# A change to a kernel

A Trainium2 kernel in raw Bass. Each change is traced through the code before it is run; then its result is given, and at the end why.

## The inputs

From the reference program:

~~~python
D_MODEL = 1024
BATCH = 1
SEQ = 512
DEPTH = 1
D_MIX = D_MODEL
CONV_CH = D_MIX // 2
CONV_WIDTH = 31
FOX_HEADS = 8
FOX_HEAD_DIM = 64
FOX_WIDTH = FOX_HEADS * FOX_HEAD_DIM
Q_BLOCK = 128
N_MEM = 256
MEM_HEADS = 4
MEM_HEAD_DIM = 128
MEM_INNER = MEM_HEADS * MEM_HEAD_DIM
D_FF = 4 * D_MODEL
EPS = 1e-6
NEG_INF = -1e30
IN_COLS = 2 * CONV_CH + 3 * FOX_WIDTH + FOX_HEADS
DEPTH_2 = 2
N_MIXERS = 2
N_MLA_LAYERS = (DEPTH_2 + 1) // N_MIXERS
N_HYENA_LAYERS = DEPTH_2 // N_MIXERS
MLA_HEADS = 8
QK_NOPE_DIM = 128
QK_ROPE_DIM = 64
V_HEAD_DIM = 128
Q_LORA_RANK = 384
KV_LORA_RANK = 256
MLA_IN_DIM = Q_LORA_RANK + KV_LORA_RANK + QK_ROPE_DIM
ROPE_THETA = 10000.0
HYENA_ORDER = 2
HYENA_EMB_DIM = 33
HYENA_FILTER_WIDTH = 64
HYENA_FAST_DECAY = 0.3
HYENA_SLOW_DECAY = 1.5
HYENA_TARGET = 1e-2
SHORT_CONV_WIDTH = 3
D_FF_2 = 2816
FFN_CONV_WIDTH = 3
NORM_EPS = 1e-5
RMS_EPS = 1e-6
DEEPNORM_ALPHA = (2.0 * DEPTH_2) ** 0.25
DEEPNORM_BETA = (8.0 * DEPTH_2) ** -0.25
def setup_inputs(seed=0):
    out = dict(first_inputs(seed))
    for name, value in second_inputs(seed + 1).items():
        if name != "x":
            out[name + "_2"] = value
    return out
def setup_inputs(seed=0):
    import zlib
    import numpy as np
    out = dict(_drawn_inputs(seed))
    spreads = {}
    factors = {'mla_g_q_2': 8.0,
     'mla_g_kv_2': 8.0,
     'hy_freq_2': 4.566,
     'hy_d_bias_2': 4.884,
     'ln1_b_2': 2.675}
    for name, (base, spread) in spreads.items():
        noise = np.random.default_rng([zlib.crc32(name.encode()), seed]).standard_normal(out[name].shape)
        drawn = base * np.exp(spread * noise) if base else spread * noise
        out[name] = __import__('jax').numpy.asarray(drawn.astype(out[name].dtype))
    for name, factor in factors.items():
        out[name] = (out[name] * factor).astype(out[name].dtype)
    return out
~~~

## The kernel

This version passes the check below. Parts that the changes do not touch are left out, as marked.

~~~python
from contextlib import ExitStack
import numpy as np
import concourse.bass as bass
from concourse import mybir
F = mybir.dt.float32
R = mybir.dt.float32r
I32 = mybir.dt.int32
ALU = mybir.AluOpType
ACT = mybir.ActivationFunctionType
AX = mybir.AxisListType.X
S = 512
D = 1024
ALPHA = float(np.float32((2.0 * 2) ** 0.25))
MAGIC = 12582912.0
TWO_PI = 6.283185307179586
# ... lines 16 to 21 stand in the diff
MLA_SCALE = float(192.0 ** -0.5)
ROOT_D = 1.0 / 32
# ... lines 24 to 31 left out
POFF, _at = {}, 0
for _n, _w in PCOLS:
    POFF[_n] = _at
# ... lines 35 to 43 stand in the diff
    *[("w_mq", i, 2048) for i in range(2)], *[("w_mo", i, 2048) for i in range(2)],
# ... lines 45 to 52 left out
for _o in range(2):
    CHUNKS += [("dft_z", 0, 2048), ("dft_i", 0, 2048)]
CHUNKS += [("hy_o", i, 2048) for i in range(4)]
CHUNKS += [("up2_1", i, 2048) for i in range(22)] + [("down2_1", i, 2048) for i in range(11)]
CH = {}
# ... lines 58 to 64 stand in the diff
        return self
QUIET = Quiet()
class Values:
# ... lines 68 to 71 left out
    def up(self, sem, *names, by=1):
        n = self.count[id(sem)] = self.count.get(id(sem), 0) + by
        for name in names:
            self.value[name] = (sem, n)
        return sem, by
    def now(self, sem):
        return sem, self.count.get(id(sem), 0)
    def at(self, *name):
        if not self.final:
            return None, 0
        return self.value[name]
class Lane:
    def __init__(self, eng):
        self.eng, self.passed = eng, {}
    def wait_ge(self, sem, value):
        if self.eng is None or self.passed.get(id(sem), 0) >= value:
            return
        self.eng.wait_ge(sem, value)
        self.passed[id(sem)] = value
# ... lines 91 to 96 left out
    def mm3(self, out, lh, ll, rh, rl, start, stop, shared=False):
        self.mm(out, ll, rh, start, False, shared)
        self.mm(out, lh, rl, False, False, shared)
        return self.mm(out, lh, rh, False, stop, shared)
    def turn(self, out, src, ident):
        return QUIET if self.eng is None else self.eng.transpose(out, src, ident)
    def act(self, out, src, fn, scale=1.0, bias=0.0, total=None):
        if self.eng is None:
            return QUIET
        if total is not None:
            return self.eng.activation(out, src, fn, bias=bias, scale=scale, accum_out=total)
        if fn == ACT.Copy:
            return self.eng.activation(out, src, fn, scale=scale)
        return self.eng.activation(out, src, fn, scale=scale, bias=bias)
    def copy(self, out, src, scale=1.0):
        return self.act(out, src, ACT.Copy, scale)
    def tt(self, out, a, b, op):
        return QUIET if self.eng is None else self.eng.tensor_tensor(out, a, b, op)
    def ts(self, out, a, s1, s2, o1, o2=None):
        if self.eng is None:
            return QUIET
        if s2 is None:
            return self.eng.tensor_scalar(out, a, s1, None, o1)
        return self.eng.tensor_scalar(out, a, s1, s2, o1, o2)
    def stt(self, out, a, s, b, o1, o2):
        if self.eng is None:
            return QUIET
        return self.eng.scalar_tensor_tensor(out=out, in0=a, scalar=s, in1=b, op0=o1, op1=o2)
    def low(self, out, src, high):
        return self.tt(out, src, high.bitcast(F), ALU.subtract)
# ... lines 127 to 132 left out
    def cast(self, out, src):
        return QUIET if self.eng is None else self.eng.tensor_copy(out, src)
    def dma(self, dst, src):
        return QUIET if self.eng is None else self.eng.dma_start(dst, src)
class Ring:
    def __init__(self, n):
        self.n, self.order, self.slot, self.before = n, [], {}, {}
# ... lines 140 to 142 left out
        self.before[name] = self.order[k - self.n] if k >= self.n else None
# ... lines 144 to 195 left out
def build(nc, t):
    es = ExitStack()
    BASE = 16512
    def sb(name, kb, shape, dt=F):
        return nc.alloc_sbuf_tensor_at(name, shape, dt, offset=BASE + int(kb * 1024))
    def sem(name):
        return es.enter_context(nc.semaphore(name))
    with es:
        psum = [es.enter_context(nc.psum_tensor(f"ps{i}", [128, 512], F)) for i in range(8)]
        acc, act_tile, dve_tile, pool_tile = sem("acc"), sem("act_tile"), sem("dve_tile"), sem("pool_tile")
        w_high, w_low, w_low2 = sem("w_high"), sem("w_low"), sem("w_low2")
        w_land = [sem(f"w_land{i}") for i in range(2)]
        kd_stored = [sem(f"kd_stored{i}") for i in range(16)]
# ... lines 209 to 215 stand in the diff
        V = Values()
        up, at, now = V.up, V.at, V.now
        ring = temporaries()
        bank_of, earlier = {}, {}
        X = sb("X", 0, [128, 8, 512])
# ... lines 221 to 223 left out
        PAR = sb("PAR", 72, [128, NPC])
        IDT = sb("IDT", 75, [128, 128])
        ONE = sb("ONE", 75.5, [128, 128])
        IDR = sb("IDR", 76, [128, 128], R)
        MKR = sb("MKR", 76.5, [128, 128], R)
        SM = sb("SM", 77, [128, 256])
        TMP = [sb(f"TMP{i}", 78 + 2 * i, [128, 512]) for i in range(6)]
        RS, DG = TMP[4], TMP[5]
        A = 90
        FW = sb("FW", A, [64, 4096])
        WPH = sb("WPH", A + 16, [64, 2048], R)
        WPL = sb("WPL", A + 24, [64, 2048], R)
        HPH = sb("HPH", A + 32, [128, 2, 4, 1024], R)
        HPL = sb("HPL", A + 64, [128, 2, 4, 1024], R)
# ... lines 238 to 244 stand in the diff
        QH = sb("QH", A + 32, [128, 4, 512], R)
# ... lines 246 to 325 left out
        def par(name, i=0, p=slice(0, 128)):
            c = POFF[name] + i
            return PAR[p, c:c + 1]
        def bank(*group):
            return psum[bank_of[group]]
        def tmp(*name):
            return TMP[ring.slot[name]]
        def blk(i):
            return slice(128 * i, 128 * i + 128)
# ... lines 335 to 341 stand in the diff
        def turned(j):
            return slice((0, 512, 896)[j], (512, 896, 1280)[j])
        def tensor_program(pe):
            turn, held, tenant, begun = [0], set(), [None] * 8, set()
            def open_bank(*group, hold=False):
# ... lines 347 to 366 left out
            def chunk(n):
                pe.wait_ge(*at("w_high", n))
                pe.wait_ge(*at("w_low", n))
                if n in SHARED:
                    pe.wait_ge(*at("w_low2", n))
                return WH[n % 2], WL[n % 2]
# ... lines 373 to 399 left out
            def gemm(group, chunks, KT, MT, operand, need, after=None, between=None, base=0, head=True):
                def step(ps, m, k, wh, wl):
                    col = (k * MT + m) * 128
                    pe.wait_ge(*at(*need(k)))
                    return pe.mm3(ps[:], wh[:, col:col + 128], wl[:, col:col + 128], *operand(k), k == 0, k == KT - 1)
                for c, n in enumerate(chunks):
                    wh, wl = chunk(n)
# ... lines 407 to 418 left out
                    else:
                        for m in range(MT):
                            g = base + c * MT + m
                            ps = open_bank(group, g)
                            for k in range(KT):
                                ins = step(ps, m, k, wh, wl)
                            ins.then_inc(*up(acc, (group, g), *[("w_used", n)] * (m == MT - 1)))
                            if after:
# ... lines 427 to 435 stand in the diff
                if l == 0:
                    pe.wait_ge(*at("zf"))
                    lhs, rhs = SM[0:33, 0:64], TMP[1][0:33, :]
                else:
                    pe.wait_ge(*at("sin", l - 1))
                    lhs, rhs = SM[0:64, 64 * l:64 * l + 64], TMP[0 if l == 1 else 3][0:64, :]
                pe.mm(ps[0:64, :], lhs, rhs, True, True).then_inc(*up(acc, ("mlp", l)))
            def make_h(sgn, o, c, rb):
                for q in (rb, 2 + rb):
                    ps = open_bank("h", sgn, o, q, c)
                    pe.wait_ge(*at("fh3"))
                    pe.wait_ge(*at("wp", sgn, o, c))
# ... lines 448 to 492 stand in the diff
                if n == 0:
                    ps = open_bank("ft_")
                    pe.wait_ge(*at("fs_"))
# ... lines 496 to 501 stand in the diff
            ps = open_bank("cum")
            pe.wait_ge(*at("lf"))
            pe.wait_ge(*at("tri"))
            for k in range(4):
                ins = pe.mm(ps[0:8, 128 * k:512], SM[:, 128 + 8 * k:136 + 8 * k], DG[:, 0:512 - 128 * k], k == 0, k == 3)
            ins.then_inc(*up(acc, ("cum",)))
            gemm("ag", CH["win_ag"][2:4], 8, 2, feat, lambda k: ("hn", 0, k), base=4, head=False)
            vb = [open_bank("v", b) for b in range(4)]
            for c, n in enumerate(CH["win_v"]):
                wh, wl = chunk(n)
# ... lines 512 to 520 left out
            def qk_tile(n):
                if n >= 8:
                    return
                wh, wl = chunk(CH["win_qk"][n // 2])
                ps = open_bank("qk", n)
                for k in range(8):
                    col = (2 * k + n % 2) * 128
# ... lines 528 to 810 left out
            for o in range(2):
                n = CH["dft_z"][o]
                wh, wl = chunk(n)
                for m in range(4):
                    for part in range(2):
                        odd = 2 * (part ^ (m // 2))
                        for c in range(2):
                            ps = open_bank("zf", o, m, part, c)
                            for kt in range(2):
                                col = kt * 1024 + 256 * m + 128 * part
# ... lines 821 to 827 left out
                wh, wl = chunk(n)
                def istep(m, k):
                    part, mf = k % 2, k // 2
                    h = part ^ (mf // 2)
                    col = 256 * (4 * part + mf)
# ... lines 833 to 852 left out
        def scalar_program(act):
            done = [0]
            def weights(n):
                while done[0] <= min(n, len(CHUNKS) - 1):
                    i = done[0]
                    done[0] += 1
                    cols, s = CHUNKS[i][2], i % 2
                    act.wait_ge(*at("w_land", i))
                    if i >= 2:
                        act.wait_ge(*at("w_used", i - 2))
                    act.copy(WH[s][:, 0:cols], W32[s][:, 0:cols]).then_inc(*up(w_high, ("w_high", i)))
            def out(*names):
# ... lines 865 to 885 stand in the diff
                    act.wait_ge(*at("ht", sgn, o, q, c))
                    if o == 1:
                        act.wait_ge(*at("sp", 0, "s" if sgn else "c", 3, c))
                        if sgn == 0:
                            act.wait_ge(*at("sp", 0, "x", 0, c))
                    high(HPH[:, sgn, q, half(c)], bank("h", sgn, o, q, c)[:], ("hp", sgn, o, q, c))
# ... lines 892 to 950 stand in the diff
                    *out(("root", *sums), ("free", *sums)))
            def roots_next():
# ... lines 953 to 962 stand in the diff
            act.wait_ge(*now(act_tile))
            act.act(e1, e1, ACT.Exp, -1.0).then_inc(*out())
            act.wait_ge(*now(act_tile))
            act.act(e1, e1, ACT.Ln, 1.0, par("one")).then_inc(*out(("ln",)))
            def gate(j):
# ... lines 968 to 976 stand in the diff
            act.wait_ge(*now(act_tile))
# ... lines 978 to 988 stand in the diff
                act.act(VH[:, b, :], bank("v", b)[:], ACT.Identity, SM[:, 4 + b:5 + b]).then_inc(*out(("vv", b, "hi")))
# ... lines 990 to 1043 left out
            for h in range(8):
# ... lines 1045 to 1055 left out
                if h == 7:
                    for j in range(4):
# ... lines 1058 to 1060 left out
                        act.wait_ge(*now(act_tile))
# ... lines 1062 to 1064 left out
                if h == 4:
                    act.wait_ge(*at("mem"))
                    act.act(MSQ[:], MX[:], ACT.Square, ROOT_D).then_inc(*out(("msq",)))
                if h == 5:
                    for j in range(4):
# ... lines 1070 to 1076 stand in the diff
                        act.wait_ge(*at("fo", 6))
                        high(HMH[k], tmp("mn", k)[:, 0:256], ("hm", k))
            mem_k_high(1)
            def y_out(s, name, Y, group, n, *need):
# ... lines 1081 to 1083 left out
                act.copy(Y[:, n, :], bank(group, n)[:]).then_inc(*out(("y", s, n)))
# ... lines 1085 to 1357 left out
        def vector_program(dve):
            taps = [0]
            def out(*names):
                return up(dve_tile, *names)
            def weights(n):
                cols, s = CHUNKS[n][2], n % 2
                h = cols // 2
                dve.wait_ge(*at("w_high", n))
                dve.low(WL[s][:, h:cols], W32[s][:, h:cols], WH[s][:, h:cols]).then_inc(*up(w_low2, ("w_low2", n)))
            def low(dst, src, hi, name, *names):
                dve.wait_ge(*at(*name, "hi"))
                dve.low(dst, src, hi).then_inc(*out(name, *names))
# ... lines 1370 to 1372 left out
            def inverse(sums, slot, names, nb=4):
# ... lines 1374 to 1382 stand in the diff
                dve.ts(kq, arg, 1.0 / TWO_PI, MAGIC, ALU.mult, ALU.add).then_inc(*out())
                dve.wait_ge(*now(dve_tile))
                dve.ts(kq, kq, MAGIC, None, ALU.subtract).then_inc(*out())
                for c in (C1, C2, C3):
                    dve.wait_ge(*now(dve_tile))
                    dve.stt(arg, kq, -c, arg, ALU.mult, ALU.add).then_inc(*out())
# ... lines 1389 to 1400 stand in the diff
                dve.wait_ge(*at("dec"))
                dve.tt(TMP[n % 2][:], bank("h", sgn, o, rb, c)[:], DEC[:, rb, half(c)], ALU.mult).then_inc(*out())
            def h_mirror(n):
                sgn, o, c, rb = UNITS[n]
                b = bank("h", sgn, o, 2 + rb, c)
                dve.wait_ge(*at("h", sgn, o, 2 + rb, c))
                dve.tt(b[:], b[:], DEC[:, 2 + rb, half(c)], ALU.mult).then_inc(*out(("hd", n)))
            def h_sum(n):
                sgn, o, c, rb = UNITS[n]
                dve.wait_ge(*at("hd", n))
                dve.tt(bank("h", sgn, o, rb, c)[:], TMP[n % 2][:], bank("h", sgn, o, 2 + rb, c)[:], ALU.add).then_inc(
                    *out(("ht", sgn, o, rb, c)))
            def h_difference(n):
                sgn, o, c, rb = UNITS[n]
                b = bank("h", sgn, o, 2 + rb, c)
                dve.tt(b[:], TMP[n % 2][:], b[:], ALU.subtract).then_inc(
                    *out(("ht", sgn, o, 2 + rb, c), *[("tf", "fa", n % 2)] * (n >= 14)))
            def h_low(n, d):
                sgn, o, c, rb = UNITS[n]
# ... lines 1420 to 1430 stand in the diff
            for n in range(17):
# ... lines 1432 to 1434 left out
                    h_decay(n)
                if n:
# ... lines 1437 to 1456 stand in the diff
            dve.tt(FZ[:], bank("f")[0:8, :], RS[0:8, :], ALU.mult).then_inc(*out(("fs_",), ("free", "f")))
            dve.wait_ge(*at("ft_"))
# ... lines 1459 to 1464 stand in the diff
            dve.wait_ge(*at("ln"))
            dve.tt(SM[:, 128:160], SM[:, 96:128], SM[:, 64:96], ALU.subtract).then_inc(*out(("lf",)))
# ... lines 1467 to 1838 left out
            for o in range(2):
                for m in range(4):
                    for c in range(2):
# ... lines 1842 to 1858 left out
                        dve.tt(q[3], pi[:], kr2, ALU.mult).then_inc(
                            *out(("yi", o, m, c), ("free", "zf", o, m, 1, c), *[("kbu", o, m)] * c))
# ... lines 1861 to 1863 left out
                    y_low(o, k)
# ... lines 1865 to 1870 stand in the diff
                        dve.wait_ge(*at("z2", 0, m))
                    dve.stt(v1, v1, db, ps[:, 0:256], ALU.mult, ALU.add).then_inc(*out())
                    dve.stt(v2, v2, db, ps[:, 0:256], ALU.mult, ALU.add).then_inc(*out())
                    dve.wait_ge(*now(dve_tile))
                    dve.tt(v1, v1, ps[:, 256:512], ALU.add).then_inc(*out())
                    dve.tt(v2, v2, ps[:, 256:512], ALU.subtract).then_inc(*out(("zv", o, m), ("free", "zi", o, m)))
                    if m % 2 == 0:
                        dve.wait_ge(*now(dve_tile))
# ... lines 1879 to 1888 left out
            hy_low(7)
# ... lines 1890 to 1896 stand in the diff
        def pool_program(pool):
            done = [0]
            def weights(n):
                while done[0] <= min(n, len(CHUNKS) - 1):
# ... lines 1901 to 1909 left out
            def out(*names):
                return up(pool_tile, *names)
            def wp(sgn, o, c):
                c0 = 2048 * o + 512 * c
# ... lines 1914 to 1921 stand in the diff
                q = 1024 * sgn + 512 * c
                pool.wait_ge(*at("wp", sgn, o, c, "hi"))
                pool.low(WPL[:, q:q + 512], filter_sum(sgn, o, c), WPH[:, q:q + 512]).then_inc(
                    *out(("wp", sgn, o, c), *[("tf", "fw", c)] * (sgn and o)))
            wp(0, 0, 0)
# ... lines 1927 to 1949 stand in the diff
                        pool.wait_ge(*at(*name, k - 1))
                    pool.wait_ge(*at(*need, 0))
                    pool.wait_ge(*at(*need, k))
# ... lines 1953 to 1974 stand in the diff
                if q > 1:
                    pool.wait_ge(*at("msum", q))
            for j in range(1, 4):
                pool.wait_ge(*at("tap", j, 30))
                if j > 1:
# ... lines 1980 to 1986 stand in the diff
            def squares(s, name, start, end):
                add_up(DG[:], lambda n: tmp(name, n)[:], min(end, 6), ("ysq", s), ("yacc", s), (name,), start)
            def post(s, Y):
                for k in range(2, 8):
                    pool.wait_ge(*at("yn", s, k))
                    pool.tt(X[:, k, :], X[:, k, :], Y[:, k, :], ALU.add).then_inc(*out(("xr", s, k)))
# ... lines 1993 to 2077 left out
        def sync_program(sp):
            def load(name, dst, src):
                sp.dma(dst, src).then_inc(*up(land[name], (name,), by=16))
            def weights(*chunks):
                for n in chunks:
                    name, i, cols = CHUNKS[n]
                    if n >= 2:
                        sp.wait_ge(*at("w_high", n - 2))
                        sp.wait_ge(*at("w_low", n - 2))
                        if n - 2 in SHARED:
                            sp.wait_ge(*at("w_low2", n - 2))
                    sp.dma(W32[n % 2][:, 0:cols], t[name][i]).then_inc(*up(w_land[n % 2], ("w_land", n), by=16))
            turn = [0]
            def store_kd(o, row, nm):
# ... lines 2092 to 2125 stand in the diff
            sp.wait_ge(*at("nlo"))
            sp.wait_ge(*at("qa"))
            sp.wait_ge(*at("ka"))
            for q, (dst, src, row) in enumerate([(QA, CHI, 0), (QA, CLO, 1), (KA, NHI, 2), (KA, NLO, 3)]):
# ... lines 2130 to 2146 stand in the diff
                if o:
                    sp.wait_ge(*at("kbu", 0, 0))
# ... lines 2149 to 2155 stand in the diff
                    elif o:
                        sp.wait_ge(*at("kbu", 0, m + 2))
                    else:
                        sp.wait_ge(*at("xs"))
                    for k in range(36):
                        sp.wait_ge(*at("kd", k))
# ... lines 2162 to 2172 stand in the diff
            for k in range(8):
# ... lines 2174 to 2194 left out
def layout(v):
    f32 = np.float32
    o = {}
    def cut(w, kt, mt):
        K, M = w.shape
        n = M // (128 * mt)
        return np.ascontiguousarray(w.reshape(kt, 128, n, mt * 128).transpose(2, 1, 0, 3).reshape(n, 128, -1))
# ... lines 2202 to 2237 left out
        up = v["ffn_w_up_2"][l]
# ... lines 2239 to 2243 left out
    fq = np.concatenate([np.arange(0, 512, 2), np.arange(1, 512, 2)])
    ph = (np.outer(fold, fq) % 1024) * (2 * np.pi / 1024)
    cr, si = np.cos(ph), -np.sin(ph)
    cr[0, 256:512] = 0.0
    si[0, 0:256] = 0.0
# ... lines 2249 to 2256 stand in the diff
    si[:, 0] = alt[0:256]
    o["dft_z"] = cut(pairs(cr, si).astype(f32), 2, 8)
# ... lines 2259 to 2264 left out
    zf = np.concatenate([ln, np.cos(fr * w), -np.sin(fr * w)], 1)[times]
    o["zfeat"] = np.ascontiguousarray(zf.T.astype(f32))
    dl = np.abs(np.linspace(np.log(0.3) / 1e-2, np.log(1.5) / 1e-2, 1024, dtype=f32))
    dec = np.exp(-ln * dl)[times]
    dec[0] = 0.0
# ... lines 2270 to 2278 left out
    def feat(x):
        return np.ascontiguousarray(x.T.reshape(8, 128, -1).transpose(1, 0, 2))
# ... lines 2281 to 2303 left out
    p[:, POFF["inv"]] = np.tile(inv, 4)
# ... lines 2305 to 2311 left out
def kernel(**inputs):
# ... lines 2313 to 2317 left out
    for name, a in arrays.items():
# ... lines 2319 to 2324 stand in the diff
    got = np.asarray(r.results[0]["out_0"])
    return np.ascontiguousarray(got.transpose(1, 0, 2).reshape(1024, 512).T)[None]
~~~

## The check

Each version is built for the chip and then run in the instruction-level simulator with its race detector on. The run must end, and the outputs must be finite and agree with the reference within bounds. A version can fail by a data race, a semaphore race, a deadlock, NaN or inf, wrong values, a read of memory that it has not written, or a refusal by the build. The simulator fills memory that was never written with NaN and refuses most reads of bytes that still belong to an earlier tile. The race detector takes semaphore waits and drains, with what follows from them, as order. Queue order serves between TensorE's matmuls and transposes, except in the row-tile case below; on another engine it does not order a compute instruction's write after an earlier compute instruction's read, whatever the distance. It also counts as data races, when nothing orders them, two engines on one PSUM bank and 32-partition quadrant, reads included; two matmuls from different row tiles of one tiling mode into one bank and quadrant; and two Pool instructions in which different Q7 cores both read or both write the same 16 partitions, the cores being counted from each operand's start partition. A wait on an engine's compute instruction covers its earlier compute instructions. Most reads of SBUF or PSUM bytes last written under another tensor's name are refused, padding included.

## Change 1, to the kernel above

~~~diff
--- before.py
+++ after.py
@@ -16,6 +16,7 @@
 C1 = 6.28125
 C2 = 0.0019350051879882812
 C3 = TWO_PI - C1 - C2
+TURN = 6.283185
 PI_IN = 3.1415925
 HALF_PI = 1.5707963267948966
 MEM_SCALE = float(128.0 ** -0.5)
@@ -35,9 +36,7 @@
     _at += _w
 NPC = _at
 CHUNKS = [
-    ("dft_c", 0, 1024), ("dft_kx", 0, 256), ("dft_s", 0, 1024),
-    ("dft_c", 0, 1024), ("dft_kx", 0, 256), ("dft_s", 0, 1024),
-    ("win_f", 0, 64), *[("win_ag", i, 2048) for i in range(4)], *[("win_v", i, 2048) for i in range(2)],
+    ("dft_cs", 0, 2048), ("dft_kx", 0, 256), *[("win_ag", i, 2048) for i in range(4)], *[("win_v", i, 2048) for i in range(2)],
     *[("win_qk", i, 2048) for i in range(4)], *[("w_mk", i, 2048) for i in range(2)],
     *[("w_out", i, 2048) for i in range(4)],
     *[("w_mv", i, 2048) for i in range(2)],
@@ -58,7 +57,7 @@
 for _i, (_n, _k, _w) in enumerate(CHUNKS):
     CH.setdefault(_n, []).append(_i)
 PIECES = {CH[_n][-1] + 2 for _n in ("w_out", "w_mo", "w_down", "mla_o", "down2_0", "hy_o")}
-SHARED = {n for n in range(7, len(CHUNKS)) if CHUNKS[n - 1][2] < 1000 or CHUNKS[n][:2] == ("hy_o", 1)}
+SHARED = {n for n in range(1, len(CHUNKS)) if CHUNKS[n - 1][2] < 1000 or CHUNKS[n][:2] == ("hy_o", 1)}
 UNITS = [(sgn, o, c, rb) for o in range(2) for sgn in range(2) for c in range(2) for rb in range(2)]
 class Quiet:
     def then_inc(self, sem, n):
@@ -209,7 +208,8 @@
         kb_land = [sem("kb_land0"), sem("kb_land1")]
         kx_land = sem("kx_land")
         land = {}
-        for name in ("par", "idt", "mk", "zf", "f1", "fw", "dec", "tri", "mem", "pos", "xs", "xl",
+        for name in ("par", "idt", "mk", "zf", "f1", "fw", "dec", "wf", "e0", "e000", "e001", "e010", "e011",
+                     "tri", "mem", "pos", "xs", "xl",
                      *[f"x{k}" for k in range(8)], *[f"aug{q}{g}" for q in range(4) for g in range(2)],
                      *[f"out{k}" for k in range(8)]):
             land[name] = sem("c_" + name)
@@ -238,7 +238,12 @@
         DEC = sb("DEC", A + 96, [128, 4, 1024])
         H3H = sb("H3H", A + 112, [64, 512], R)
         H3L = sb("H3L", A + 114, [64, 512], R)
-        STG = [X[:, k, :] for k in range(8)] + [sb(f"STG{k}", A + 96 + 2 * k, [128, 512])[:] for k in range(8)]
+        STG = [sb(f"STG{k}", 32 + 2 * k if k < 4 else A + 88 + 2 * k, [128, 512])[:] for k in range(12)]
+        F32 = sb("F32", A + 116, [128, 64])
+        FH = sb("FH", A + 116.25, [128, 64], R)
+        FL = sb("FL", A + 116.5, [128, 64], R)
+        E0 = [TMP[4][0:1, :], TMP[5][0:1, :]]
+        EB = sb("EB", 34, [16, 128])
         KD, XD = t["kd"], t["xd"]
         HH = sb("HH", A, [128, 8, 512], R)
         HL = sb("HL", A + 16, [128, 8, 512], R)
@@ -335,7 +340,9 @@
         def half(c):
             return slice(512 * c, 512 * c + 512)
         def filter_sum(sgn, o, c):
-            return TMP[2 + c][0:64, :] if o else X[0:64, (0, 1, 6, 7)[2 * sgn + c], :]
+            return TMP[2 + c][0:64, :] if o or sgn else STG[c][0:64, :]
+        def staged(k):
+            return STG[k % 4 if k < 28 else k - 24]
         def logits(h, i):
             c = 128 if i == 1 else 0
             return bank("fs", h, max(i, 1))[:, c:c + 128 * (i + 1)]
@@ -427,9 +434,6 @@
                                 after(g)
             def feat(k):
                 return HH[:, k, :], HL[:, k, :]
-            pe.wait_ge(*at("ones"))
-            pe.wait_ge(*at("idt"))
-            pe.wait_ge(*at("mkr"))
             for l in range(3):
                 ps = open_bank("mlp", l)
                 pe.wait_ge(*at("f1"))
@@ -448,45 +452,39 @@
                     w = 1024 * sgn + 512 * c
                     pe.mm3(ps[:], H3H[:, blk(q)], H3L[:, blk(q)], WPH[:, w:w + 512], WPL[:, w:w + 512],
                            True, True).then_inc(*up(acc, ("h", sgn, o, q, c)))
-            def make_first(o):
-                ps = open_bank("e0", o)
-                for m in range(8):
-                    pe.wait_ge(*at("wp", 0, o, m // 4))
-                    ins = pe.mm3(ps[:, 2 * m:2 * m + 2], WPH[:, blk(m)], WPL[:, blk(m)], H3H[:, 0:2], H3L[:, 0:2],
-                                 True, True)
-                ins.then_inc(*up(acc, ("e0", o)))
             def spectrum(n, o, kind, part, nm, between=None):
                 wh, wl = chunk(n)
                 for c in range(2):
                     for m in range(nm):
                         ps = open_bank("sp", o, kind, m, c)
                         for kt in range(2):
-                            col = kt * 128 * nm + 128 * m
+                            col = kt * 128 * nm + 128 * m + 1024 * part
                             q = 2 * (part ^ (m // 2)) + kt
                             pe.wait_ge(*at("hp", part, o, q, c))
                             ins = pe.mm3(ps[:], wh[:, col:col + 128], wl[:, col:col + 128], HPH[:, part, q, half(c)],
                                          HPL[:, part, q, half(c)], kt == 0, kt == 1)
-                        last = [("w_used", n)] * (m == nm - 1 and c == 1)
+                        last = [("w_used", n)] * (m == nm - 1 and c == 1 and o == 1 and kind != "c")
                         ins.then_inc(*up(acc, ("sp", o, kind, m, c), *last))
                         if between and m < 2:
                             between(c, m)
             for c in range(2):
                 for rb in range(2):
                     make_h(0, 0, c, rb)
-            make_first(0)
             spectrum(0, 0, "c", 0, 4, lambda c, rb: make_h(1, 0, c, rb))
             spectrum(1, 0, "x", 0, 1)
-            spectrum(2, 0, "s", 1, 4, lambda c, rb: make_h(0, 1, c, rb))
-            make_first(1)
-            spectrum(3, 1, "c", 0, 4, lambda c, rb: make_h(1, 1, c, rb))
-            spectrum(4, 1, "x", 0, 1)
-            spectrum(5, 1, "s", 1, 4)
-            wh, wl = chunk(6)
+            spectrum(0, 0, "s", 1, 4, lambda c, rb: make_h(0, 1, c, rb))
+            spectrum(0, 1, "c", 0, 4, lambda c, rb: make_h(1, 1, c, rb))
+            spectrum(1, 1, "x", 0, 1)
+            spectrum(0, 1, "s", 1, 4)
+            pe.wait_ge(*at("ones"))
+            pe.wait_ge(*at("idt"))
+            pe.wait_ge(*at("mkr"))
+            pe.wait_ge(*at("wf_"))
             ps = open_bank("f")
             for k in range(8):
                 pe.wait_ge(*at("hn", 0, k))
-                ins = pe.mm3(ps[0:8, :], wh[:, 8 * k:8 * k + 8], wl[:, 8 * k:8 * k + 8], *feat(k), k == 0, k == 7)
-            ins.then_inc(*up(acc, ("f",), ("w_used", 6)))
+                ins = pe.mm3(ps[0:8, :], FH[:, 8 * k:8 * k + 8], FL[:, 8 * k:8 * k + 8], *feat(k), k == 0, k == 7)
+            ins.then_inc(*up(acc, ("f",)))
             column_sum([(("xcol",), DG, ("xacc", 7), None, ("xcol",))])
             spread("rs", 0, slot=4)
             def turn_f(n):
@@ -496,6 +494,10 @@
                     for b in range(4):
                         ins = pe.turn(ps[:, 8 * b:8 * b + 8], FZ[:, blk(b)], IDT[0:8, 0:8])
                     ins.then_inc(*up(acc, ("ft_",)))
+                if n == 1:
+                    ps = open_bank("eb")
+                    pe.wait_ge(*at("e0"))
+                    pe.turn(ps[:, 0:16], EB[:], IDT[0:16, 0:16]).then_inc(*up(acc, ("eb",)))
             reserve("co", 0)
             reserve("co", 1)
             gemm("ag", CH["win_ag"][0:2], 8, 2, feat, lambda k: ("hn", 0, k), turn_f)
@@ -865,21 +867,17 @@
                 return up(act_tile, *names)
             def high(dst, src, name, scale=1.0):
                 act.copy(dst, src, scale).then_inc(*out((*name, "hi")))
-            act.wait_ge(*at("idt"))
-            act.copy(IDR[:], IDT[:])
-            act.wait_ge(*at("mk"))
-            act.copy(MKR[:], TMP[0][:, 0:128]).then_inc(*out(("mkr",)))
-            act.wait_ge(*at("par"))
+            act.wait_ge(*at("ones"))
+            act.act(SM[64:128, 255:256], ONE[64:128, 0:1], ACT.Sin)
             def sine(l):
                 a = TMP[3 if l == 1 else 0][0:64, :]
                 act.wait_ge(*at("arg", l))
-                act.act(a, a, ACT.Sin).then_inc(*out(("sin", l)))
+                act.act(a, a, ACT.Sin, -TURN).then_inc(*out(("sin", l)))
             def wp_high(sgn, o, c):
                 q = 1024 * sgn + 512 * c
                 act.wait_ge(*at("wpt", sgn, o, c))
                 if o == 1:
                     act.wait_ge(*at("h", sgn, 0, 3, 1))
-                    act.wait_ge(*at("e0", 0))
                 high(WPH[:, q:q + 512], filter_sum(sgn, o, c), ("wp", sgn, o, c))
             def h_high(sgn, o, c, rb):
                 for q in (rb, 2 + rb):
@@ -892,59 +890,66 @@
             sine(0)
             wp_high(0, 0, 0)
             sine(1)
-            weights(0)
             wp_high(0, 0, 1)
             sine(2)
             act.wait_ge(*at("sin", 2))
             high(H3H[:], TMP[0][0:64, :], ("fh3",))
             wp_high(1, 0, 0)
             wp_high(1, 0, 1)
-            for c in range(2):
-                for rb in range(2):
-                    h_high(0, 0, c, rb)
+            h_high(0, 0, 0, 0)
+            weights(0)
+            h_high(0, 0, 0, 1)
+            act.wait_ge(*at("idt"))
+            act.copy(IDR[:], IDT[:])
+            act.wait_ge(*at("mk"))
+            act.copy(MKR[:], TMP[5][:, 0:128]).then_inc(*out(("mkr",)))
+            h_high(0, 0, 1, 0)
+            weights(1)
+            act.wait_ge(*at("wf"))
+            high(FH[:], F32[:], ("wfh",))
+            h_high(0, 0, 1, 1)
             turn = [0]
             def stage(o, kind, m, c):
                 k = turn[0]
-                s = k % 8 + (8 if k >= 28 else 0)
                 turn[0] += 1
                 act.wait_ge(*at("sp", o, kind, m, c))
-                if 8 <= k < 28:
-                    act.wait_ge(*at("kd", k - 8))
+                if 4 <= k < 28:
+                    act.wait_ge(*at("kd", k - 4))
                 if k == 28:
                     act.wait_ge(*at("ht", 1, 1, 3, 1))
-                act.copy(STG[s], bank("sp", o, kind, m, c)[:]).then_inc(
+                act.copy(staged(k), bank("sp", o, kind, m, c)[:]).then_inc(
                     *out(("stage", k), ("free", "sp", o, kind, m, c)))
             def x_high(k):
+                act.wait_ge(*at("par"))
                 act.wait_ge(*at("x", k))
-                act.wait_ge(*at("sp", 1, "x", 0, 1))
+                act.wait_ge(*at("h", 1, 1, 3, 1))
                 act.act(HH[:, k, :], X[:, k, :], ACT.Identity, par("g_mix_pre", k)).then_inc(*out(("hn", 0, k, "hi")))
                 if ring.before["xs", k] is not None:
                     act.wait_ge(*at("tf", *ring.before["xs", k]))
                 act.act(tmp("xs", k)[:], X[:, k, :], ACT.Square, ROOT_D).then_inc(*out(("xsq", k)))
             for o in range(2):
-                weights(3 * o + 1)
-                if o == 1:
-                    wp_high(1, 1, 0)
-                    wp_high(1, 1, 1)
                 for c in range(2):
                     for m in range(4):
                         stage(o, "c", m, c)
-                        if m % 2:
+                        if m in (0, 2):
                             h_high(1, o, c, m // 2)
-                weights(3 * o + 2)
-                stage(o, "x", 0, 0)
-                stage(o, "x", 0, 1)
-                weights(3 * o + 3)
-                if o == 0:
-                    wp_high(0, 1, 0)
-                    wp_high(0, 1, 1)
+                        if m == 1 and o == 0 and c == 1:
+                            wp_high(0, 1, 0)
+                            wp_high(0, 1, 1)
+                for c in range(2):
+                    stage(o, "x", 0, c)
+                    if o == 1:
+                        x_high(c)
                 for c in range(2):
                     for m in range(4):
                         stage(o, "s", m, c)
-                        if o == 1:
-                            x_high(4 * c + m)
-                        elif m % 2:
+                        if o == 1 and 4 * c + m < 6:
+                            x_high(4 * c + m + 2)
+                        if o == 0 and m in (0, 2):
                             h_high(0, 1, c, m // 2)
+                        if m == 1 and o == 0 and c == 1:
+                            wp_high(1, 1, 0)
+                            wp_high(1, 1, 1)
             def root(sums, slot, eps, nb=4):
                 act.wait_ge(*at(*sums))
                 act.act(SM[:, slot:slot + nb], bank(*sums)[:, 0:nb], ACT.Sqrt, 1.0, par(eps)).then_inc(
@@ -953,10 +958,13 @@
                 act.act(SM[:, 255:256], par("one"), ACT.Sqrt)
             def scale_out(name):
                 act.wait_ge(*at("rs", name))
+                if name == 0:
+                    act.wait_ge(*at("e010"))
                 act.copy(RS[:], bank("rs", name)[:]).then_inc(*out(("rscale", name), ("free", "rs", name)))
+            roots_next()
+            weights(2)
             root(("xcol",), 0, "eps6")
             scale_out(0)
-            weights(7)
             z, e1 = SM[:, 32:64], SM[:, 64:96]
             act.wait_ge(*at("fz"))
             act.act(e1, z, ACT.Abs).then_inc(*out())
@@ -968,9 +976,9 @@
                 act.wait_ge(*at("gz", j))
                 g = tmp("sg", j)[:]
                 act.act(g, g, ACT.Sigmoid).then_inc(*out(("sig", j)))
-            weights(8)
+            weights(3)
             gate(0)
-            weights(9)
+            weights(4)
             gate(1)
             act.wait_ge(*at("cum"))
             high(CHI[:], bank("cum")[0:8, :], ("cum_",))
@@ -978,11 +986,11 @@
             act.copy(NHI[:], CHI[:].bitcast(F), -1.0).then_inc(*out(("nhi",)))
             act.wait_ge(*at("cum_"))
             act.copy(NLO[:], CLO[:].bitcast(F), -1.0).then_inc(*out(("nlo",)))
-            weights(10)
+            weights(5)
             gate(2)
-            weights(11)
+            weights(6)
             gate(3)
-            weights(13)
+            weights(8)
             for b in range(4):
                 act.wait_ge(*at("v", b))
                 act.wait_ge(*at("inv", "xs"))
@@ -1070,7 +1078,7 @@
                         act.wait_ge(*at("xc", j))
                         act.act(CO2[:, j, :], CO[:, j, :], ACT.Square, 512.0 ** -0.5).then_inc(*out(("csq", j)))
                     root(("ms",), 24, "eps6", 2)
-                    weights(18)
+                    weights(13)
                 if h == 6:
                     for k in range(8):
                         act.wait_ge(*at("mnt", k))
@@ -1374,9 +1382,8 @@
                 dve.wait_ge(*at("root", *sums))
                 dve.recip(SM[:, slot + 4:slot + 4 + nb], SM[:, slot:slot + nb]).then_inc(*out(*names))
             dve.fill(ONE[:], 1.0).then_inc(*out(("ones",)))
-            dve.wait_ge(*at("par"))
-            dve.wait_ge(*at("idt"))
-            dve.wait_ge(*at("mkr"))
+            dve.wait_ge(*at("f1"))
+            dve.ts(SM[0:64, 196:197], SM[0:64, 195:196], 1.0 / TWO_PI, None, ALU.mult).then_inc(*out())
             def reduce_angle(arg, P, *names):
                 kq = TMP[4][0:P, :]
                 dve.wait_ge(*now(dve_tile))
@@ -1389,12 +1396,24 @@
                 dve.wait_ge(*now(dve_tile))
                 dve.ts(arg, arg, PI_IN, -PI_IN, ALU.min, ALU.max).then_inc(*out(*names))
             def layer(l):
-                arg = TMP[3 if l == 1 else 0][0:64, :]
-                dve.wait_ge(*at("f1"))
+                arg, kq = TMP[3 if l == 1 else 0][0:64, :], TMP[4][0:64, :]
+                dve.wait_ge(*now(dve_tile))
                 dve.wait_ge(*at("mlp", l))
-                dve.ts(arg, bank("mlp", l)[0:64, :], SM[0:64, 192 + l:193 + l], SM[0:64, 195:196], ALU.add,
+                dve.ts(arg, bank("mlp", l)[0:64, :], SM[0:64, 192 + l:193 + l], SM[0:64, 196:197], ALU.add,
                        ALU.mult).then_inc(*out(("free", "mlp", l)))
-                reduce_angle(arg, 64, ("arg", l))
+                dve.wait_ge(*now(dve_tile))
+                dve.ts(kq, arg, MAGIC, None, ALU.add).then_inc(*out())
+                dve.wait_ge(*now(dve_tile))
+                dve.stt(arg, kq, MAGIC, arg, ALU.subtract, ALU.subtract).then_inc(*out(("arg", l)))
+            def keep_first(n):
+                sgn, o, c, rb = UNITS[n]
+                if sgn or rb:
+                    return
+                dve.wait_ge(*at("mkr"))
+                if o:
+                    dve.wait_ge(*at(f"e00{c}"))
+                dve.wait_ge(*at("h", 0, o, 0, c))
+                dve.cast(E0[c], bank("h", 0, o, 0, c)[0:1, :]).then_inc(*out(("first", o, c)))
             def h_decay(n):
                 sgn, o, c, rb = UNITS[n]
                 dve.wait_ge(*at("h", sgn, o, rb, c))
@@ -1420,11 +1439,6 @@
                 q = 2 * d + rb
                 low(HPL[:, sgn, q, half(c)], bank("h", sgn, o, q, c)[:], HPH[:, sgn, q, half(c)],
                     ("hp", sgn, o, q, c), ("free", "h", sgn, o, q, c))
-            def d_bias(o):
-                w = POFF["d_bias"] + 8 * o
-                dve.wait_ge(*at("e0", o))
-                dve.tt(SM[:, 232 + 8 * o:240 + 8 * o], bank("e0", o)[:, 0:16:2], PAR[:, w:w + 8], ALU.add).then_inc(
-                    *out(("db", o), ("free", "e0", o)))
             for l in range(3):
                 layer(l)
             low(H3L[:], TMP[0][0:64, :], H3H[:], ("fh3",))
@@ -1437,20 +1451,20 @@
                     h_low(n - 1, 1)
                 if n < 16:
                     h_mirror(n)
+                    keep_first(n)
                     h_sum(n)
                     h_difference(n)
-                if n in (5, 13):
-                    d_bias(n // 8)
+            dve.wait_ge(*at("par"))
             for k in range(8):
                 dve.wait_ge(*at("hn", 0, k, "hi"))
                 dve.stt(HL[:, k, :], X[:, k, :], par("g_mix_pre", k), HH[:, k, :].bitcast(F), ALU.mult,
                         ALU.subtract).then_inc(*out(("hn", 0, k)))
+            weights(2)
             inverse(("xcol",), 0, [("inv", "xs"), ("col", "rs", 0)])
-            for k in range(28, 36):
+            for k in range(24, 36):
                 dve.wait_ge(*at("kd", k))
             dve.wait_ge(*at("sp", 1, "s", 3, 1))
             dve.fill(U[:, :, 0:30], 0.0).then_inc(*out(("u0",)))
-            weights(7)
             bf = PAR[:, POFF["b_forget"]:POFF["b_forget"] + 8]
             dve.wait_ge(*at("f"))
             dve.wait_ge(*at("rscale", 0))
@@ -1459,6 +1473,10 @@
             for b in range(4):
                 ins = dve.tt(SM[:, 32 + 8 * b:40 + 8 * b], bank("ft_")[:, 8 * b:8 * b + 8], bf, ALU.add)
             ins.then_inc(*out(("fz",), ("free", "ft_")))
+            db = POFF["d_bias"]
+            dve.wait_ge(*at("eb"))
+            dve.tt(SM[:, 232:248], bank("eb")[:, 0:16], PAR[:, db:db + 16], ALU.add).then_inc(
+                *out(("bias",), ("free", "eb")))
             dve.wait_ge(*at("fz"))
             dve.ts(SM[:, 96:128], SM[:, 32:64], 0.0, None, ALU.min).then_inc(*out())
             dve.wait_ge(*now(dve_tile))
@@ -1865,6 +1883,7 @@
                 for m in range(8):
                     ps, db = bank("zi", o, m), SM[:, 232 + 8 * o + m:233 + 8 * o + m]
                     v1, v2 = VG[0][:, m, 0:256], VG[0][:, m, 256:512]
+                    dve.wait_ge(*at("bias"))
                     dve.wait_ge(*at("zi", o, m))
                     dve.wait_ge(*at("zs", o, m))
                     if o:
@@ -1890,7 +1909,7 @@
             dve.wait_ge(*at("xl"))
             for n in range(8):
                 if n == 1:
-                    weights(127)
+                    weights(CH["hy_o"][1])
                 deep(2, "ho", n)
             deep_norm(2)
             ffn(1)
@@ -1914,8 +1933,9 @@
                 pool.wait_ge(*at("fw"))
                 if o:
                     pool.wait_ge(*at("fh3"))
-                if o and sgn:
-                    pool.wait_ge(*at("wp", 0, 1, c))
+                    pool.wait_ge(*at("wp", 1 - sgn, sgn, c))
+                if (sgn, o, c) == (1, 0, 1):
+                    pool.wait_ge(*at("mlp", 2))
                 pool.tt(filter_sum(sgn, o, c), FW[:, c0:c0 + 512], FW[:, c0 + 1024:c0 + 1536],
                         ALU.subtract if sgn else ALU.add).then_inc(*out(("wpt", sgn, o, c)))
             def wp_low(sgn, o, c):
@@ -1927,23 +1947,20 @@
             wp(0, 0, 1)
             wp_low(0, 0, 0)
             wp(1, 0, 0)
+            wp_low(0, 0, 1)
             wp(1, 0, 1)
-            wp_low(0, 0, 1)
-            weights(0)
             wp_low(1, 0, 0)
             wp_low(1, 0, 1)
-            weights(2)
-            wp(0, 1, 0)
-            wp(0, 1, 1)
-            wp_low(0, 1, 0)
-            wp_low(0, 1, 1)
-            weights(3)
-            wp(1, 1, 0)
-            wp(1, 1, 1)
-            weights(4)
-            wp_low(1, 1, 0)
-            wp_low(1, 1, 1)
-            weights(6)
+            weights(0)
+            weights(1)
+            pool.wait_ge(*at("wfh", "hi"))
+            pool.low(FL[:], F32[:], FH[:]).then_inc(*out(("wf_",)))
+            for sgn in range(2):
+                for c in range(2):
+                    wp(sgn, 1, c)
+                for c in range(2):
+                    wp_low(sgn, 1, c)
+            pool.wait_ge(*at("e011"))
             def add_up(dst, tile, n, need, name, freed=None, start=1):
                 for k in range(start, n + 1):
                     if k > 1:
@@ -1953,22 +1970,23 @@
                     names = [("tf", *freed, i) for i in ((0, 1) if k == 1 else (k,))] if freed else []
                     pool.tt(dst, tile(0) if k == 1 else dst, tile(k), ALU.add).then_inc(*out((*name, k), *names))
             add_up(DG[:], lambda k: tmp("xs", k)[:], 7, ("xsq",), ("xacc",), ("xs",))
-            weights(8)
+            weights(3)
             def gate(j):
                 pool.wait_ge(*at("sig", j))
                 pool.tt(tmp("sg", j)[:], tmp("sg", j)[:], RS[:], ALU.mult).then_inc(*out(("sgm", j)))
             gate(0)
-            weights(9)
+            weights(4)
             gate(1)
             for k in range(28, 36):
                 pool.wait_ge(*at("kd", k))
+            pool.wait_ge(*at("f"))
             pool.fill(QA[:].bitcast(F), 1.0).then_inc(*out(("qa",)))
             pool.fill(KA[:].bitcast(F), 1.0).then_inc(*out(("ka",)))
-            weights(10)
+            weights(5)
             gate(2)
-            weights(11)
+            weights(6)
             gate(3)
-            weights(17)
+            weights(12)
             pool.wait_ge(*at("msq"))
             for q in (4, 2, 1):
                 pool.tt(MSQ[:, 0:q, :], MSQ[:, 0:q, :], MSQ[:, q:2 * q, :], ALU.add).then_inc(*out(("msum", q)))
@@ -1980,7 +1998,7 @@
                     pool.wait_ge(*at("cacc", j - 1))
                 pool.tt(DG[:], CO[:, 0, :] if j == 1 else DG[:], CO[:, j, :], ALU.add).then_inc(*out(("cacc", j)))
             add_up(CO2[:, 0, :], lambda j: CO2[:, j, :], 3, ("csq",), ("c2acc",))
-            weights(18)
+            weights(13)
             for k in range(8):
                 pool.wait_ge(*at("hm", k, "hi"))
                 pool.low(HML[:, k, :], tmp("mn", k)[:, 0:256], HMH[k]).then_inc(*out(("hm", k), ("tf", "mn", k)))
@@ -2092,34 +2110,43 @@
                 for c in range(2):
                     for m in range(nm):
                         k = turn[0]
-                        s = k % 8 + (8 if k >= 28 else 0)
                         turn[0] += 1
                         sp.wait_ge(*at("stage", k))
-                        sp.dma(KD[o, row + 2 * m, :, half(c)], STG[s]).then_inc(*up(kd_stored[s], ("kd", k), by=16))
+                        sp.dma(KD[o, row + 2 * m, :, half(c)], staged(k)).then_inc(
+                            *up(kd_stored[k % 4 if k < 28 else k - 24], ("kd", k), by=16))
+            def store_first(o):
+                for c in range(2):
+                    sp.wait_ge(*at("first", o, c))
+                    load(f"e0{o}{c}", t["ed"][o:o + 1, half(c)], E0[c])
+            load("f1", SM[0:64, :], t["fsmall"])
+            load("zf", TMP[1][0:33, :], t["zfeat"])
+            load("fw", FW[:], t["fw_out"])
+            load("dec", DEC[:], t["decay"])
+            weights(0)
+            load("idt", IDT[:], t["consts"][:, 0:128])
+            load("mk", TMP[5][:, 0:128], t["consts"][:, 128:256])
             load("par", PAR[:], t["par"])
-            load("idt", IDT[:], t["consts"][:, 0:128])
-            load("mk", TMP[0][:, 0:128], t["consts"][:, 128:256])
-            load("zf", TMP[1][0:33, :], t["zfeat"])
-            load("f1", SM[0:64, :], t["fsmall"])
-            load("fw", FW[:], t["fw_out"])
-            weights(0)
-            load("dec", DEC[:], t["decay"])
-            weights(1, 2, 3)
+            load("wf", F32[:], t["win_f"][0])
+            weights(1)
+            for k in range(8):
+                sp.dma(X[:, k, :], t["xt"][:, k, :]).then_inc(*up(land[f"x{k}"], ("x", k), by=16))
+            store_first(0)
+            weights(2)
             store_kd(0, 0, 4)
-            weights(4)
+            weights(3)
             store_kd(0, 8, 1)
-            weights(5)
             store_kd(0, 1, 4)
-            weights(6)
+            store_first(1)
             store_kd(1, 0, 4)
-            weights(7)
             store_kd(1, 8, 1)
-            weights(8)
-            for k in range(8):
-                sp.wait_ge(*at("kd", 20 + (k - 20) % 8))
-                sp.dma(X[:, k, :], t["xt"][:, k, :]).then_inc(*up(land[f"x{k}"], ("x", k), by=16))
             store_kd(1, 1, 4)
-            weights(9, 10, 11)
+            weights(4, 5, 6)
+            for o in range(2):
+                for c in range(2):
+                    sp.wait_ge(*at(f"e0{o}{c}"))
+            for k in range(24, 28):
+                sp.wait_ge(*at("kd", k))
+            load("e0", EB[:], t["ed"].rearrange("o (m p) -> (o m) p", p=128))
             sp.wait_ge(*at("rs", 0))
             load("tri", DG[:], t["consts"][:, 256:768])
             sp.wait_ge(*at("nhi"))
@@ -2130,17 +2157,17 @@
                 for g in range(2):
                     sp.dma(dst[row:row + 97:32, g, :].bitcast(F), src[4 * g:4 * g + 4, :].bitcast(F)).then_inc(
                         *up(land[f"aug{q}{g}"], ("aug", q, g), by=16))
-            weights(*range(12, 20))
+            weights(*range(7, 15))
             sp.wait_ge(*at("qk", 7))
             load("mem", MX[:], t["memt"])
-            weights(*range(20, 65))
+            weights(*range(15, 60))
             sp.wait_ge(*at("rps", 3))
             load("pos", POSI[:], t["pos"])
-            weights(*range(65, 114))
+            weights(*range(60, 109))
             for k in range(8):
                 sp.wait_ge(*at("x1", 1, k))
             load("xs", XD, X[:])
-            weights(*range(114, 125))
+            weights(*range(109, 120))
             for o in range(2):
                 for i in (22, 23):
                     sp.wait_ge(*at("hyu", i))
@@ -2149,7 +2176,7 @@
                 for k in (8, 9, 26, 27)[2 * o:2 * o + 2]:
                     sp.wait_ge(*at("kd", k))
                 sp.dma(KX[:], KD[o, 8]).then_inc(*up(kx_land, ("kx", o), by=16))
-                weights(125 + 2 * o)
+                weights(120 + 2 * o)
                 for m in range(4):
                     if m >= 2:
                         sp.wait_ge(*at("kbu", o, m - 2))
@@ -2162,11 +2189,11 @@
                     sp.dma(KB[m % 2][:].rearrange("p (a c) -> p a c", a=2),
                            KD[o, 2 * m:2 * m + 2].rearrange("a p c -> p a c")).then_inc(
                         *up(kb_land[m % 2], ("kb", o, m), by=16))
-                weights(126 + 2 * o)
+                weights(121 + 2 * o)
             sp.wait_ge(*at("kbu", 1, 2))
             sp.wait_ge(*at("kbu", 1, 3))
             load("xl", X[:], XD)
-            weights(*range(129, len(CHUNKS)))
+            weights(*range(124, len(CHUNKS)))
             for k in range(8):
                 sp.wait_ge(*at("x1", 3, k))
                 load(f"out{k}", t["out"][:, k, :], X[:, k, :])
@@ -2249,8 +2276,7 @@
     alt = (-1.0) ** tt_
     crx = cr[:, 0:128].copy()
     crx[:, 0] = alt[fold]
-    o["dft_c"] = cut(cr.astype(f32), 2, 4)
-    o["dft_s"] = cut(si.astype(f32), 2, 4)
+    o["dft_cs"] = np.concatenate([cut(cr.astype(f32), 2, 4), cut(si.astype(f32), 2, 4)], 2)
     o["dft_kx"] = cut(crx.astype(f32), 2, 1)
     ph = (np.outer(2 * tt_[0:256] + 1, fq) % 2048) * (2 * np.pi / 2048)
     cr, si = np.cos(ph), -np.sin(ph)
@@ -2319,6 +2345,7 @@
         t[name] = nc.dram_tensor(f"in_{name}", a.shape, mybir.dt.from_np(a.dtype), kind="ExternalInput").ap()
     t["out"] = nc.dram_tensor("out_0", (128, 8, 512), F, kind="ExternalOutput").ap()
     t["kd"] = nc.dram_tensor("kd", (2, 9, 128, 1024), F, kind="Internal").ap()
+    t["ed"] = nc.dram_tensor("ed", (2, 1024), F, kind="Internal").ap()
     t["xd"] = nc.dram_tensor("xd", (128, 8, 512), F, kind="Internal").ap()
     build(nc, t)
     r = _run(nc, [{f"in_{n}": a for n, a in arrays.items()}], core_ids=[0])
~~~

### Trace

1. Hunks in order.
- `TURN = 6.283185` is added, a scale for the sine.
- CHUNKS: `dft_c`/`dft_s`, each listed twice, become one `dft_cs` of 2048 columns. `dft_kx` stays once and `win_f` leaves the ring. Every chunk number falls by 5 from `win_v` on, by 5 from 7 as well.
- SHARED starts at 1: chunk 2, which follows the 256-column `dft_kx`.
- Semaphores `wf`, `e0`, `e000` to `e011` are added.
- STG becomes 12 slots: 0 to 3 at 32 to 40 KB, 4 to 11 at A+96 to A+112. F32, FH, FL sit at A+116 and up, E0 in row 0 of TMP4 and TMP5, EB at 34 KB.
- `filter_sum` and `staged` get new slots.
- TensorE: the ones/idt/mkr waits move later, `make_first` goes, spectra reuse chunks 0 and 1, `f` uses FH/FL, and a transpose `eb` is added.
- ScalarE: a Sin preload, a scaled sine, MKR and IDR copied later, staging and `x_high` reordered, chunk numbers changed.
- VectorE: the angle in turns, `keep_first`, no `d_bias`, a `bias` add, more `kd` waits.
- Pool: wp order, FL, waits on `e011` and `f`.
- Sync: load order, `store_first`, the EB load, chunk ranges.
- Host: `dft_cs` and DRAM tensor `ed`.

2. Chunk numbers. Is the shift uniform? The old list had 6 DFT entries and `win_f` before `win_ag` at 7; the new one has 2, so `win_ag` starts at 2. Then 7→2, 8→3, 13→8, 18→13, 17→12, 125→120, 129→124, all minus 5. This agrees with `CH["hy_o"][1]`, which replaces 127 by 122: 120 to 123 are the two orders' `dft_z`/`dft_i`, so `hy_o` begins at 124 and its second is 125. Before, `hy_o` began at 129, and the literal 127 stood in the passing code. SHARED contains `CHUNKS[n][:2] == ("hy_o", 1)`, but it is also true for a chunk behind one under 1000 columns. By the printed `CHUNKS += [("hy_o", i, 2048) ...]`, `weights(*range(124, len(CHUNKS)))` follows `weights(121 + 2 * o)` with last value 123. If `up2_1` (22) and `down2_1` (11) follow, then `hy_o`[1] is 125 in the new numbering, where 130 would be the old one. Lines 45 to 52 are left out, so the old 127 cannot be judged; the symbolic form names the chunk that SHARED names.

3. The sine. `stt(arg, kq, MAGIC, arg, subtract, subtract)` gives round(a) − a, and scale −TURN gives 2π(a − round(a)). The magnitude is at most 0.5 · 6.283185 = 3.1415925, equal to PI_IN. The values are sound. SM[0:64,196] is written from column 195 after `f1`, and `layer(0)` opens with `dve.wait_ge(*now(dve_tile))`, so the scalar has landed.

4. TMP4 and TMP5 as E0. TMP4 is `kq` in each layer. Layer 2's `stt` reads it and increments `arg`; the first `keep_first` cast would write it. MKR is read from TMP5 by ScalarE, and the cast into E0[1] must follow that copy. `keep_first` waits for `mkr`, whose increment follows `sine(2)`, which waited on `("arg", 2)`. Both accesses are ordered by that wait. What must happen on ScalarE before `mkr` is reached?

5. ScalarE's queue in the new text after the sines: `wp_high(1, 0, 1)`, then `h_high(0, 0, 0, 0)`, `weights(0)`, `h_high(0, 0, 0, 1)`, the `idt` wait, the IDR copy, the `mk` wait, and `act.copy(MKR[:], TMP[5][:, 0:128]).then_inc(*out(("mkr",)))`. Inside `h_high(0,0,0,0)`, the loop `for q in (rb, 2 + rb)` takes q = 0 and 2. Each trip begins with `act.wait_ge(*at("ht", sgn, o, q, c))`, so ScalarE needs ("ht",0,0,0,0) and ("ht",0,0,2,0).

6. Who raises those? Only `h_sum(n)` with `*out(("ht", sgn, o, rb, c))` and `h_difference(n)` with `("ht", sgn, o, 2 + rb, c)`. UNITS is built `for o ... for sgn ... for c ... for rb`, giving (sgn,o,c,rb) = (0,0,0,0) at n = 0, so both increments belong to n = 0 on VectorE.

7. VectorE's trip n = 0: after the decay call and no `h_low(n - 1, 1)`, the body is `h_mirror(n)`, `keep_first(n)`, `h_sum(n)`, `h_difference(n)`. Does `keep_first(0)` return early? `if sgn or rb: return` has sgn = 0 and rb = 0, so no. The next line is `dve.wait_ge(*at("mkr"))`, with no condition on c. The cast at c = 0 goes to TMP4, yet the wait applies all the same.

8. Could Lane drop that wait? `self.passed.get(id(sem), 0) >= value` needs VectorE to have passed an `act_tile` value at least that of `mkr`. Values are counted in ScalarE's program order, so `mkr` lies above the four `hp` "hi" increments of the two `h_high` calls. Before trip 0, VectorE's `act_tile` waits are for the sines and `low(H3L...)` on ("fh3","hi"), all below it. The wait is emitted.

9. The ring is therefore closed. VectorE stands at `mkr` before `h_sum(0)`. ScalarE stands at ("ht",0,0,0,0) before the MKR copy, and that count comes from `h_sum(0)`. Waits sit in each engine's own instruction stream, and the Trainium skill's architecture page says each engine runs its own stream and synchronises only by semaphores, so neither stream can skip ahead. No other engine raises `dve_tile` or `act_tile`. At n = 2, the first c = 1 unit, the same wait would fall after `h_sum(1)` and would be reachable; at n = 0 it is not.

10. Was this ring in the old text? There `mkr` was ScalarE's first work after `idt` and `mk`, ahead of every `h_high`, so VectorE's old `mkr` wait was met. The move behind `h_high(0,0,0,1)` together with the new wait creates it.

11. Remaining places, briefly. FL and FH are written before `wf_`, and the `f` matmul waits for it. EB overlaps STG1 (34 to 36 KB), and its load waits for `kd` 24 to 27. `store_first` waits on `first`, which lies behind the stuck `keep_first`. What else lives at 32 to 40 KB is left out. Before the stall only the MLP, the filter sums and the first h matmuls run. The `wp` sums go through STG0 and STG1, then TMP2 and TMP3; `wp(1,0,1)` waits for ("mlp",2) before TMP3 is rewritten, although `sine(1)` wrote TMP3 and that matmul read it, so the reuse is ordered.

12. Weighing: the cycle between `mkr` and ("ht",0,0,0,0) is certain on every schedule and comes very early. No race was found in what runs before it. The forecast is that the run stops with VectorE and ScalarE waiting on each other.

Verdict before the run: it deadlocks (chance of passing: 3 in 100).

### Result

The version deadlocked.

~~~text
DeadlockException: Deadlock detected!
simulate(): machine quiescent with 32 timeline(s) still parked — deadlock:
  core 0 I-1677: parked on SemWait { wait: SyncWait { sync_type: semaphore, id: 102, ant_name: Some("dve_tile"), wait_mode: sem_ge_imm, wait_value: Some(16), wait_reg: None }, receive_overhead_ns: 8 }
  core 0 I-226: parked on SemWait { wait: SyncWait { sync_type: semaphore, id: 102, ant_name: Some("dve_tile"), wait_mode: sem_ge_imm, wait_value: Some(15), wait_reg: None }, receive_overhead_ns: 0 }
  core 0 I-3854: parked on SemWait { wait: SyncWait { sync_type: semaphore, id: 101, ant_name: Some("act_tile"), wait_mode: sem_ge_imm, wait_value: Some(13), wait_reg: None }, receive_overhead_ns: 7 }
[cut]
~~~

## Trying a fix

Step 9 found this ring: `act_tile` 13 is VectorE's wait for `mkr`, `dve_tile` 16 ScalarE's for ("ht",0,0,0,0), `dve_tile` 15 Sync's for ("first",0,0). Only c = 1 needs `mkr`. A like ring runs through `eb` and `weights(4, 5, 6)`; `h_sum` races the cast.

~~~diff
--- before.py
+++ after.py
@@ -1410,5 +1410,6 @@
                 if sgn or rb:
                     return
-                dve.wait_ge(*at("mkr"))
+                if c:
+                    dve.wait_ge(*at("mkr"))
                 if o:
                     dve.wait_ge(*at(f"e00{c}"))
@@ -1451,6 +1452,6 @@
                     h_low(n - 1, 1)
                 if n < 16:
+                    keep_first(n)
                     h_mirror(n)
-                    keep_first(n)
                     h_sum(n)
                     h_difference(n)
@@ -2141,5 +2142,4 @@
             store_kd(1, 8, 1)
             store_kd(1, 1, 4)
-            weights(4, 5, 6)
             for o in range(2):
                 for c in range(2):
@@ -2148,4 +2148,5 @@
                 sp.wait_ge(*at("kd", k))
             load("e0", EB[:], t["ed"].rearrange("o (m p) -> (o m) p", p=128))
+            weights(4, 5, 6)
             sp.wait_ge(*at("rs", 0))
             load("tri", DG[:], t["consts"][:, 256:768])
~~~

At n = 2 the `mkr` wait follows both units ScalarE needs. Casting before `h_mirror` lets the `hd` wait cover the cast's bank read before `h_sum` overwrites it. Loading EB before `weights(4, 5, 6)` opens a second ring: `eb`, `e0`, `w_high` 4, gate 0, and likely `gz` behind VectorE's `eb` wait. The remaining risk is left-out layout: EB at 34 KB may share bytes with U or a later tensor. Chance of passing: 66 in 100.

The patched version passed the check.

The run confirms the repair in simulation; the patched version was not run on a chip. The patch cures the printed ring. No run tested the other two hunks alone: "A like ring runs through `eb`" rests on left-out `gz` lines, and the race of `h_sum` on the check's rule. Moving `weights(4, 5, 6)` whole orders more than that ring needs: only chunk 6's load waits for `w_high` 4, so by the printed lines the loads of chunks 4 and 5 could have stayed, which no run tested.

## Why change 1 failed

The deciding rule, that each engine runs its own stream and synchronises only through semaphores, is the Trainium skill's (architecture page). Its hang guide names unsatisfiable waits as a cause, so a chip would hang too. In the passing kernel VectorE also waited for `mkr`, but ScalarE copied MKR before any `h_high`, so nothing behind VectorE's wait was needed to meet it.

The trace in hindsight. The forecast was right; steps 5 to 9 decided it.

Step 8 is wrong in "VectorE's `act_tile` waits are for the sines": `layer` waits on `mlp`, which is `acc`. The printed earlier wait is ("fh3","hi"), value 6, still below that of `mkr`.

Step 11 is wrong in "only the MLP, the filter sums and the first h matmuls run": the first unit's decay and mirror also precede the stall. It also passed over two things that the patched version mends: no wait ordered the cast of `keep_first` before the write of `h_sum`, and the EB load stood behind `weights(4, 5, 6)`.

Step 2 guessed over left-out lines, taking Sync's load indices for the transforms' numbers: "`hy_o` begins at 124 and its second is 125". The old literal 127 less 5 gives 122 for the second, so likely 121 for the first.

To carry over. When a change moves a semaphore's increment, or adds or moves a wait for it, check that the increment does not need, directly or through other engines, a count which the waiting engine raises only after that wait; in a loop, check each trip, beginning with the first.
